# The projection pass turns its normalised q and k tiles two tiles behind instead of one, on all engines, with one extra wait before the second half's row turns

A Trainium2 kernel in raw Bass, reviewed for correctness before it was run.

## The reference

~~~python
import math
import jax, jax.numpy as jnp
from jax import lax
import numpy as np
D_MODEL = 1024
BATCH = 1
SEQ = 2048
DEPTH = 1
DEC_BATCH = 8
DEC_SEQ = 4
PAST_LEN = 512
PAGE_SIZE = 128
H_A = 4
DH_A = 64
DV_A = 2 * DH_A
W_A = H_A * DV_A
H_B = 8
DH_B = 64
W_B = H_B * DH_B
Q_BLOCK = 128
EPS = 1e-6
NEG_INF = -1e30
FORGET_BIAS = 3.0
_SIZES = (2 * H_A * DH_A, 2 * H_A * DH_A, W_A, W_A, W_B, W_B, W_B, H_B, W_B, D_MODEL, D_MODEL)
D_IN = sum(_SIZES)
kernel_name = 'diff_fox_gated_hybrid_step'
def _rms(x):
    xf = x.astype(jnp.float32)
    return (xf * lax.rsqrt(jnp.mean(xf * xf, axis=-1, keepdims=True) + EPS)).astype(x.dtype)
def _alibi_slopes():
    return jnp.asarray(2.0 ** (-8.0 * np.arange(1, H_A + 1) / H_A), jnp.float32)
def _lambda_init(layer):
    return 0.8 - 0.6 * math.exp(-0.3 * layer)
def _layer_inputs(x, c, w_ada, b_ada, w_in, b_f, g_q_a, g_k_a, g_q_b, g_k_b):
    B, T, _ = x.shape
    shift, scale, gate_res = jnp.split(jax.nn.silu(c) @ w_ada + b_ada, 3, axis=-1)
    h = _rms(x) * (1 + scale[:, None, :]) + shift[:, None, :]
    z = h @ w_in
    q_a, k_a, v_a, gate_a, q_b, k_b, v_b, f_b, gate_b, m_a, m_b = jnp.split(
        z, np.cumsum(_SIZES)[:-1].tolist(), axis=-1)
    q_a = _rms(q_a.reshape(B, T, 2, H_A, DH_A)) * g_q_a
    k_a = _rms(k_a.reshape(B, T, 2, H_A, DH_A)) * g_k_a
    v_a = v_a.reshape(B, T, H_A, DV_A)
    q_b = _rms(q_b.reshape(B, T, H_B, DH_B)) * g_q_b
    k_b = _rms(k_b.reshape(B, T, H_B, DH_B)) * g_k_b
    v_b = v_b.reshape(B, T, H_B, DH_B)
    logf = jax.nn.log_sigmoid((f_b + b_f).astype(jnp.float32))
    return q_a, k_a, v_a, gate_a, q_b, k_b, v_b, logf, gate_b, m_a, m_b, gate_res
def _diff_attn(q, k, v, q_pos, k_pos, slopes, lam):
    s = jnp.einsum('bqmhd,bkmhd->bmhqk', q, k, preferred_element_type=jnp.float32) * (DH_A ** -0.5)
    dist = (q_pos[:, None] - k_pos[None, :]).astype(jnp.float32)
    s = jnp.where(dist >= 0, s - slopes[:, None, None] * dist, NEG_INF)
    p = jax.nn.softmax(s, axis=-1)
    p = p[:, 0] - lam * p[:, 1]
    return jnp.einsum('bhqk,bkhd->bqhd', p.astype(v.dtype), v)
def _forgetting_attn(q, k, v, F_q, F_k, q_pos, k_pos):
    s = jnp.einsum('bqhd,bkhd->bhqk', q, k, preferred_element_type=jnp.float32) * (DH_B ** -0.5)
    s = s + jnp.swapaxes(F_q, 1, 2)[..., :, None] - jnp.swapaxes(F_k, 1, 2)[..., None, :]
    s = jnp.where(q_pos[:, None] >= k_pos[None, :], s, NEG_INF)
    p = jax.nn.softmax(s, axis=-1)
    return jnp.einsum('bhqk,bkhd->bqhd', p.astype(v.dtype), v)
def _prompt_mix(q_a, k_a, v_a, q_b, k_b, v_b, logf, slopes, lam):
    B, T = q_a.shape[:2]
    F = jnp.cumsum(logf, axis=1)
    k_pos = jnp.arange(T, dtype=jnp.int32)
    def block(i):
        start = i * Q_BLOCK
        q_pos = start + jnp.arange(Q_BLOCK, dtype=jnp.int32)
        qa = lax.dynamic_slice_in_dim(q_a, start, Q_BLOCK, axis=1)
        qb = lax.dynamic_slice_in_dim(q_b, start, Q_BLOCK, axis=1)
        Fq = lax.dynamic_slice_in_dim(F, start, Q_BLOCK, axis=1)
        return (_diff_attn(qa, k_a, v_a, q_pos, k_pos, slopes, lam),
                _forgetting_attn(qb, k_b, v_b, Fq, F, q_pos, k_pos))
    o_a, o_b = lax.map(block, jnp.arange(T // Q_BLOCK, dtype=jnp.int32))
    o_a = jnp.moveaxis(o_a, 0, 1).reshape(B, T, H_A, DV_A)
    o_b = jnp.moveaxis(o_b, 0, 1).reshape(B, T, H_B, DH_B)
    return o_a, o_b
def _gather_pages(pool, page_table):
    g = pool[page_table]
    return g.reshape(g.shape[0], g.shape[1] * g.shape[2], *g.shape[3:])
def _sample_mix(q_a, k_a, v_a, q_b, k_b, v_b, logf, pool_a_k, pool_a_v, pool_b_k, pool_b_v,
                pool_b_logf, page_table, slopes, lam):
    T = q_a.shape[1]
    ka = jnp.concatenate([_gather_pages(pool_a_k, page_table), k_a], axis=1)
    va = jnp.concatenate([_gather_pages(pool_a_v, page_table), v_a], axis=1)
    kb = jnp.concatenate([_gather_pages(pool_b_k, page_table), k_b], axis=1)
    vb = jnp.concatenate([_gather_pages(pool_b_v, page_table), v_b], axis=1)
    F_past = jnp.cumsum(_gather_pages(pool_b_logf, page_table).astype(jnp.float32), axis=1)
    F_new = F_past[:, -1:, :] + jnp.cumsum(logf, axis=1)
    F_k = jnp.concatenate([F_past, F_new], axis=1)
    past = ka.shape[1] - T
    q_pos = past + jnp.arange(T, dtype=jnp.int32)
    k_pos = jnp.arange(past + T, dtype=jnp.int32)
    o_a = _diff_attn(q_a, ka, va, q_pos, k_pos, slopes, lam)
    o_b = _forgetting_attn(q_b, kb, vb, F_new, F_k, q_pos, k_pos)
    return o_a, o_b
def _merge(x, o_a, o_b, gate_a, gate_b, m_a, m_b, gate_res, g_sub_a, w_out_a, w_out_b, w_o, lam_init):
    B, T = x.shape[:2]
    o_a = _rms(o_a) * g_sub_a * (1.0 - lam_init)
    y_a = (o_a.reshape(B, T, W_A) * jax.nn.silu(gate_a)) @ w_out_a
    y_b = (o_b.reshape(B, T, W_B) * jax.nn.silu(gate_b)) @ w_out_b
    y = (jax.nn.sigmoid(m_a) * y_a + jax.nn.sigmoid(m_b) * y_b) @ w_o
    return x + gate_res[:, None, :] * y
def setup_inputs(seed: int = 0) -> dict:
    key = jax.random.key(seed)
    ks = jax.random.split(key, 32)
    n_pages = PAST_LEN // PAGE_SIZE
    n_used = DEC_BATCH * n_pages
    n_pool = n_used + (n_used + 3) // 4
    def nrm(k, shape, s=1.0):
        return s * jax.random.normal(k, shape, jnp.float32)
    return {
        'x_prompt': nrm(ks[0], (BATCH, SEQ, D_MODEL)),
        'x_sample': nrm(ks[1], (DEC_BATCH, DEC_SEQ, D_MODEL)),
        'cache_a_k': nrm(ks[2], (DEPTH, n_pool, PAGE_SIZE, 2, H_A, DH_A)),
        'cache_a_v': nrm(ks[3], (DEPTH, n_pool, PAGE_SIZE, H_A, DV_A)),
        'cache_b_k': nrm(ks[4], (DEPTH, n_pool, PAGE_SIZE, H_B, DH_B)),
        'cache_b_v': nrm(ks[5], (DEPTH, n_pool, PAGE_SIZE, H_B, DH_B)),
        'cache_b_logf': jax.nn.log_sigmoid(FORGET_BIAS + nrm(ks[6], (DEPTH, n_pool, PAGE_SIZE, H_B))),
        'page_table': jax.random.permutation(ks[7], n_pool)[:n_used].reshape(DEC_BATCH, n_pages).astype(jnp.int32),
        'c_prompt': nrm(ks[8], (BATCH, D_MODEL)),
        'c_sample': nrm(ks[9], (DEC_BATCH, D_MODEL)),
        'w_ada': nrm(ks[10], (DEPTH, D_MODEL, 3 * D_MODEL), D_MODEL ** -0.5),
        'b_ada': nrm(ks[11], (DEPTH, 3 * D_MODEL), 0.1),
        'w_in': nrm(ks[12], (DEPTH, D_MODEL, D_IN), D_MODEL ** -0.5),
        'b_f': FORGET_BIAS + nrm(ks[13], (DEPTH, H_B), 0.5),
        'g_q_a': 1.0 + nrm(ks[14], (DEPTH, DH_A), 0.02),
        'g_k_a': 1.0 + nrm(ks[15], (DEPTH, DH_A), 0.02),
        'g_q_b': 1.0 + nrm(ks[16], (DEPTH, DH_B), 0.02),
        'g_k_b': 1.0 + nrm(ks[17], (DEPTH, DH_B), 0.02),
        'lambda_q1': nrm(ks[18], (DEPTH, DH_A), 0.1),
        'lambda_k1': nrm(ks[19], (DEPTH, DH_A), 0.1),
        'lambda_q2': nrm(ks[20], (DEPTH, DH_A), 0.1),
        'lambda_k2': nrm(ks[21], (DEPTH, DH_A), 0.1),
        'g_sub_a': 1.0 + nrm(ks[22], (DEPTH, DV_A), 0.02),
        'w_out_a': nrm(ks[23], (DEPTH, W_A, D_MODEL), W_A ** -0.5),
        'w_out_b': nrm(ks[24], (DEPTH, W_B, D_MODEL), W_B ** -0.5),
        'w_o': nrm(ks[25], (DEPTH, D_MODEL, D_MODEL), D_MODEL ** -0.5),
    }
def reference(x_prompt, x_sample, cache_a_k, cache_a_v, cache_b_k, cache_b_v, cache_b_logf, page_table,
              c_prompt, c_sample, w_ada, b_ada, w_in, b_f, g_q_a, g_k_a, g_q_b, g_k_b,
              lambda_q1, lambda_k1, lambda_q2, lambda_k2, g_sub_a, w_out_a, w_out_b, w_o):
    slopes = _alibi_slopes()
    xp, xs = x_prompt, x_sample
    st = {n: [] for n in ('kap', 'vap', 'kbp', 'vbp', 'lfp', 'kas', 'vas', 'kbs', 'vbs', 'lfs')}
    for l in range(DEPTH):
        lam_init = _lambda_init(l)
        lam = (jnp.exp(jnp.sum(lambda_q1[l].astype(jnp.float32) * lambda_k1[l].astype(jnp.float32)))
               - jnp.exp(jnp.sum(lambda_q2[l].astype(jnp.float32) * lambda_k2[l].astype(jnp.float32)))
               + lam_init)
        proj = (w_ada[l], b_ada[l], w_in[l], b_f[l], g_q_a[l], g_k_a[l], g_q_b[l], g_k_b[l])
        out = (g_sub_a[l], w_out_a[l], w_out_b[l], w_o[l], lam_init)
        q_a, k_a, v_a, ga, q_b, k_b, v_b, lf, gb, ma, mb, gr = _layer_inputs(xp, c_prompt, *proj)
        o_a, o_b = _prompt_mix(q_a, k_a, v_a, q_b, k_b, v_b, lf, slopes, lam)
        xp = _merge(xp, o_a, o_b, ga, gb, ma, mb, gr, *out)
        st['kap'].append(k_a); st['vap'].append(v_a); st['kbp'].append(k_b)
        st['vbp'].append(v_b); st['lfp'].append(lf)
        q_a, k_a, v_a, ga, q_b, k_b, v_b, lf, gb, ma, mb, gr = _layer_inputs(xs, c_sample, *proj)
        o_a, o_b = _sample_mix(q_a, k_a, v_a, q_b, k_b, v_b, lf, cache_a_k[l], cache_a_v[l], cache_b_k[l],
                               cache_b_v[l], cache_b_logf[l], page_table, slopes, lam)
        xs = _merge(xs, o_a, o_b, ga, gb, ma, mb, gr, *out)
        st['kas'].append(k_a); st['vas'].append(v_a); st['kbs'].append(k_b)
        st['vbs'].append(v_b); st['lfs'].append(lf)
    return (xp, xs,
            jnp.stack(st['kap']), jnp.stack(st['vap']), jnp.stack(st['kbp']), jnp.stack(st['vbp']), jnp.stack(st['lfp']),
            jnp.stack(st['kas']), jnp.stack(st['vas']), jnp.stack(st['kbs']), jnp.stack(st['vbs']), jnp.stack(st['lfs']))
_drawn_inputs = setup_inputs
def setup_inputs(seed=0):
    import zlib
    import numpy as np
    out = dict(_drawn_inputs(seed))
    spreads = {}
    factors = {'cache_b_logf': 4.401,
     'g_q_a': 8.0,
     'g_k_a': 3.031,
     'g_q_b': 8.0,
     'g_k_b': 2.83,
     'lambda_q2': 5.886,
     'lambda_k2': 4.073,
     'g_sub_a': 8.0}
    for name, (base, spread) in spreads.items():
        noise = np.random.default_rng([zlib.crc32(name.encode()), seed]).standard_normal(out[name].shape)
        drawn = base * np.exp(spread * noise) if base else spread * noise
        out[name] = __import__('jax').numpy.asarray(drawn.astype(out[name].dtype))
    for name, factor in factors.items():
        out[name] = (out[name] * factor).astype(out[name].dtype)
    return out
~~~

## The kernel before

This version passed the check below.

Parts that the change does not touch are left out, as marked.

~~~python
from contextlib import ExitStack
import numpy as np
import concourse.bass as bass
from concourse import mybir
P = 128
F32 = mybir.dt.float32
F32R = mybir.dt.float32r
BF16 = mybir.dt.bfloat16
I32 = mybir.dt.int32
ALU = mybir.AluOpType
ACT = mybir.ActivationFunctionType
AX = mybir.AxisListType
ds = bass.ds
D = 1024
KD = D // P
SEQ = 2048
NB, NT = 8, 4
SR = NB * NT
HA, HB, DH, DVA = 4, 8, 64, 128
W = 512
NPG, PG = 4, 128
PAST = NPG * PG
TILES = SEQ // P
HALF = TILES // 2
GROUP = 4
NU = 2 * HA + HB
EPS = 1e-6
NEG = -1e30
LAM_INIT = 0.8 - 0.6
POS = 6
SLOPES = [2.0 ** (-8.0 * (h + 1) / HA) for h in range(HA)]
C_QA, C_KA, C_VA, C_GA = 0, W, 2 * W, 3 * W
C_QB, C_KB, C_VB, C_F = 4 * W, 5 * W, 6 * W, 7 * W
C_GB = C_F + HB
C_M = C_GB + W
# ... lines 36 to 45 left out
def program(nc, t):
    with ExitStack() as ctx:
# ... lines 48 to 51 left out
        with ExitStack() as c3:
            first_buffers(k, c3)
            with ExitStack() as raw:
                k.w_raw = raw.enter_context(nc.sbuf_tensor("w_raw", [P, KD, 512], F32, side="right"))
                with ExitStack() as c2:
                    k.h_hi = c2.enter_context(nc.sbuf_tensor("h_hi", [P, KD, HALF * P], F32R))
                    k.h_lo = c2.enter_context(nc.sbuf_tensor("h_lo", [P, KD, HALF * P], F32R))
# ... lines 59 to 77 left out
def tools(k, ctx, tag):
    nc = k.nc
    def sb(name, shape, dt=F32):
        return ctx.enter_context(nc.sbuf_tensor(f"{tag}_{name}", shape, dt))
    def ps(name, shape, dt=F32):
        return ctx.enter_context(nc.psum_tensor(f"{tag}_{name}", shape, dt))
    def sem(name):
        k.sems.append(nc.alloc_semaphore(f"{tag}_{name}"))
# ... lines 86 to 93 left out
def persistent(k):
# ... lines 95 to 97 left out
    def dram(name, shape, dt=F32):
        return nc.dram_tensor(f"scratch_{name}", shape, dt, kind="Internal").ap()
# ... lines 100 to 132 left out
def head(k):
    nc, t = k.nc, k.t
    RING, NG, NC = 3, HALF // GROUP, NB + 1
    GRING = 2 * RING
    CB = 512
# ... lines 138 to 142 left out
    N = NG * KD
    with ExitStack() as ctx:
# ... lines 145 to 168 left out
        w_used, one_added, ada_done, ada_turned, mod_done, gate_used, gate_done, wf_high = (
            sem(n) for n in ("w_used", "one_added", "ada_done", "ada_turned", "mod_done", "gate_used", "gate_done", "wf_high"))
        ss_done, mean_done, rstd_done, xn_done, turned, hf_done, hi_act, hi_dve, lo_done = (
            sem(n) for n in ("ss_done", "mean_done", "rstd_done", "xn_done", "turned", "hf_done", "hi_act", "hi_dve", "lo_done"))
        def gate_w(kt):
            place = kt % GRING
            return w[:, (KD - RING + place // 2) % RING, (place % 2) * D:(place % 2 + 1) * D]
        with nc.Block() as block:
# ... lines 177 to 232 left out
            def _(act):
# ... lines 234 to 243 left out
                for n in range(NG * GROUP):
# ... lines 245 to 247 left out
                    if n:
                        act.wait_ge(ss_done, n)
                    a.activation(junk[:], x[:, g, j, :], ACT.Square, accum_out=ss[:, g, j:j + 1]).then_inc(ss_done, 1)
                act.wait_ge(xs_loaded, 16)
                act.wait_ge(ss_done, NG * GROUP)
                a.activation(junk[SR:2 * SR, :], xs, ACT.Square, accum_out=ss_s).then_inc(ss_done, 1)
                act.wait_ge(dots_done, 1)
                a.activation(exps[:], dots[:], ACT.Exp).then_inc(exps_done, 1)
# ... lines 256 to 266 left out
            def _(dve):
# ... lines 268 to 278 left out
                for g in range(NG):
                    dve.wait_ge(ss_done, (g + 1) * GROUP)
                    v.tensor_scalar(rstd[:, g, :], ss[:, g, :], 1.0 / D, EPS, ALU.mult, ALU.add).then_inc(mean_done, 1)
                    dve.wait_ge(rstd_done, g + 1)
                    for j in range(GROUP):
                        last = v.tensor_scalar(x[:, g, j, :], x[:, g, j, :], rstd[:, g, j:j + 1], None, ALU.mult)
                    last.then_inc(xn_done, 1)
                dve.wait_ge(ss_done, NG * GROUP + 1)
                v.tensor_scalar(rstd_s, ss_s, 1.0 / D, EPS, ALU.mult, ALU.add).then_inc(mean_done, 1)
                dve.wait_ge(rstd_done, NG + 1)
# ... lines 289 to 507 left out
def later_rows(k, ctx, ps):
# ... lines 509 to 517 left out
    e.loaded = [sem("loaded0"), sem("loaded1")]
    (e.raw_loaded, e.ss_done, e.mean_done, e.rstd_done, e.xn_done, e.turned, e.hf_done, e.hi_act, e.hi_dve, e.lo_done) = (
        sem(n) for n in ("raw_loaded", "ss_done", "mean_done", "rstd_done", "xn_done", "turned", "hf_done", "hi_act",
                         "hi_dve", "lo_done"))
    return e
later_on_act = lambda n: n % 3 == 0
later_act_high = lambda n: sum(later_on_act(x) for x in range(n + 1))
later_dve_high = lambda n: sum(not later_on_act(x) for x in range(n + 1))
def later_load(k, e, sp, g):
    rows = k.t["x_prompt"][0].rearrange("(g t p) d -> g p t d", t=GROUP, p=P)
    sp.dma_start(e.x[g], rows[HALF // GROUP + g]).then_inc(e.loaded[g], 16)
def later_weights(k, e, sp):
    sp.wait_ge(e.turned, KD)
    for kt, rows in enumerate(weight_rows(k, C_VA)):
        sp.dma_start(k.w_raw[:, kt, :], rows).then_inc(e.raw_loaded, 16)
def later_squares(k, e, act, g):
    act.wait_ge(e.loaded[g], 16)
    for j in range(GROUP):
        if j:
            act.wait_ge(e.ss_done, GROUP * g + j)
        k.nc.scalar.activation(e.junk, e.x[g][:, j, :], ACT.Square, accum_out=e.ss[:, g, j:j + 1]).then_inc(e.ss_done, 1)
def later_mean(k, e, dve, g):
    dve.wait_ge(e.ss_done, GROUP * (g + 1))
    k.nc.vector.tensor_scalar(e.rstd[:, g, :], e.ss[:, g, :], 1.0 / D, EPS, ALU.mult, ALU.add).then_inc(e.mean_done, 1)
def later_root(k, e, pool, g):
    pool.wait_ge(e.mean_done, g + 1)
    k.nc.gpsimd.tensor_tensor(e.rstd[:, g, :], e.rstd[:, g, :], k.neg_half[:, 0:GROUP], ALU.pow).then_inc(e.rstd_done, 1)
def later_scaled(k, e, dve, g):
    dve.wait_ge(e.rstd_done, g + 1)
    for j in range(GROUP):
        last = k.nc.vector.tensor_scalar(e.x[g][:, j, :], e.x[g][:, j, :], e.rstd[:, g, j:j + 1], None, ALU.mult)
    last.then_inc(e.xn_done, 1)
def later_turn(k, e, pe, n):
    g, kt = n // KD, n % KD
    if kt == 0:
        pe.wait_ge(e.xn_done, g + 1)
    if n >= 2:
        pe.wait_ge(e.hf_done, n - 1)
        if later_on_act(n - 2):
            pe.wait_ge(e.hi_act, later_act_high(n - 2))
    for j in range(GROUP):
        last = k.nc.tensor.transpose(e.ps[:, n % 2, j * P:(j + 1) * P], e.x[g][:, j, kt * P:(kt + 1) * P], k.ident[:])
    last.then_inc(e.turned, 1)
def later_high(k, e, act, n):
    g, kt = n // KD, n % KD
    cols, src = slice(g * 512, (g + 1) * 512), e.ps[:, n % 2, :]
    sc, sh = k.scaleT[:, kt, SR:SR + 1], k.shiftT[:, kt, SR:SR + 1]
    act.wait_ge(e.turned, n + 1)
    if n >= 2:
        act.wait_ge(e.lo_done, n - 1)
    k.nc.scalar.activation(e.hf[:, n % 2, :], src, ACT.Identity, scale=sc, bias=sh).then_inc(e.hf_done, 1)
    if later_on_act(n):
        k.nc.scalar.activation(k.h_hi[:, kt, cols], src, ACT.Identity, scale=sc, bias=sh).then_inc(e.hi_act, 1)
def later_low(k, e, dve, n):
    g, kt = n // KD, n % KD
    cols = slice(g * 512, (g + 1) * 512)
    hi, lo = k.h_hi[:, kt, cols], k.h_lo[:, kt, cols]
    dve.wait_ge(e.hf_done, n + 1)
    if later_on_act(n):
        dve.wait_ge(e.hi_act, later_act_high(n))
    else:
        k.nc.vector.tensor_copy(hi, e.hf[:, n % 2, :]).then_inc(e.hi_dve, 1)
        dve.wait_ge(e.hi_dve, later_dve_high(n))
    k.nc.vector.tensor_tensor(lo, e.hf[:, n % 2, :], hi.bitcast(F32), ALU.subtract).then_inc(e.lo_done, 1)
def split_product(nc, out, left, right, terms, first=True, last=True):
    for n, (lt, rt) in enumerate(terms):
        ins = nc.tensor.matmul(out, left(*lt), right(*rt), start=first and n == 0, stop=last and n == len(terms) - 1)
    return ins
HI, LO = 0, 1
# ... lines 587 to 598 left out
def forget_buffers(k, ctx):
    sb, _, sem = tools(k, ctx, "forget")
    ALL = TILES + 1
# ... lines 602 to 667 left out
def forget_rows_high(k, f, act, ps):
    act.wait_ge(f.turned, 1)
    k.nc.scalar.activation(f.rows[HI][:], ps[:, 2 * P:4 * P].rearrange("p (g c) -> p g c", g=2), ACT.Copy).then_inc(f.hi_done, 1)
def forget_rows_low(k, f, dve, ps):
    dve.wait_ge(f.hi_done, 1)
    k.nc.vector.tensor_tensor(f.rows[LO][:], ps[:, 2 * P:4 * P].rearrange("p (g c) -> p g c", g=2), f.rows[HI][:].bitcast(F32), ALU.subtract).then_inc(f.lo_done, 1)
def forget_store(k, f, sp):
    t = k.t
    sp.wait_ge(f.logf_done, 1)
    sp.dma_start(t["logf_prompt"].rearrange("(t p) h -> p t h", p=P), k.logf[:, 0:TILES, :]).then_inc(f.stored, 16)
    sp.dma_start(t["logf_sample"], k.logf[0:SR, TILES, :]).then_inc(f.stored, 16)
    sp.wait_ge(f.bias_done, 2)
    sp.dma_start(k.bias_col.rearrange("u p t -> p u t"), f.bias_c[:]).then_inc(f.stored, 16)
    sp.wait_ge(f.lo_done, 1)
    for part in (HI, LO):
        sp.dma_start(k.bias_row[part].rearrange("(g r) p -> r g p", g=2), f.rows[part][:].bitcast(F32)).then_inc(f.stored, 16)
def project(k, half):
    nc, t = k.nc, k.t
    T = HALF + half
    R = 4 if T % 2 == 0 else 3
    row0 = half * HALF * P
    w_in = t["w_in"][0]
    g_names = ("g_q_a", "g_k_a", "g_q_b", "g_k_b")
    chunks = [("v", 0, C_VA), ("v", 1, C_VB), ("k", 0, C_KA), ("k", 1, C_KB), ("q", 0, C_QA), ("q", 1, C_QB)]
    if half == 0:
        chunks = [("raw", 0, C_GA), ("raw", 1, C_GB)] + chunks
    NM = 0 if half else 4
    tiles = [(c, j, kind, b) for c, (kind, b, _) in enumerate(chunks) for j in range(T)]
    M0 = NM * T
    def rows_of(j):
        return P if j < HALF else SR
    def dram_rows(ap, j):
        r = row0 + j * P if j < HALF else SEQ
        return ap[r:r + rows_of(j)]
    def out_rows(name, j):
        if j < HALF:
            r = row0 + j * P
            return t[f"{name}_prompt"][r:r + P, :]
        return t[f"{name}_sample"]
    turned_tiles = [n for n, (_, _, kind, _) in enumerate(tiles) if kind in "qk"]
    turn_index = {n: i for i, n in enumerate(turned_tiles)}
    parts_index = {n: i for i, n in enumerate(x for x in turned_tiles if tiles[x][1] < HALF)}
    v_index = {n: i for i, n in enumerate(n for n, (_, j, kind, _) in enumerate(tiles) if kind == "v" and j < HALF)}
    dve_tiles = [n for n, (_, _, kind, _) in enumerate(tiles) if kind in "qk"]
    dve_before = {n: sum(x <= n for x in dve_tiles) for n in range(-2, len(tiles))}
    stored_before, seen = [], [NM * T // R + 1] * R
    for n, (_, _, kind, _) in enumerate(tiles):
        stored_before.append(list(seen))
        if kind != "q":
            seen[n % R] += 1
    assert M0 % R == 0
    with ExitStack() as ctx:
        sb, ps, sem = tools(k, ctx, f"proj{half}")
        w_raw = k.w_raw
        w_parts = k.gate_w.parts if half else [[first_places(k)[part], sb(n, [P, KD, 512], F32R)[:]] for part, n in ((HI, "w_hi"), (LO, "w_lo"))]
# ... lines 723 to 740 left out
        LAST = (len(chunks) - 1) * T
# ... lines 742 to 758 left out
        with nc.Block() as block:
            def store_parts(sp, n):
                _, j, kind, b = tiles[n]
                i, r = parts_index[n], row0 + j * P
                sp.wait_ge(t_done, turn_index[n] + 1)
                for part, dst in zip(turned_parts, (k.q_hi, k.q_lo) if kind == "q" else (k.k_hi, k.k_lo)):
                    sp.dma_start(dst[4 * b:4 * b + 4, :, r:r + P].rearrange("u p r -> p u r"),
                                 part[:, i % 2, :, :].bitcast(F32)).then_inc(parts_stored[i % 2], 16)
            def turned_high(act, n):
                i = parts_index[n]
                act.wait_ge(turned, turn_index[n] + 1)
                if i >= 2:
                    act.wait_ge(parts_stored[i % 2], 32 * (i // 2))
                else:
                    act.wait_ge(v_stored[i], 32 * len(range(i, len(v_index), 2)))
                nc.scalar.activation(turned_parts[HI][:, i % 2, :, :], ps_t[:, turn_index[n] % 2, :, :],
                                     ACT.Copy).then_inc(t_hi_done, 1)
            def turned_low(dve, n):
                _, j, kind, b = tiles[n]
                q = turn_index[n]
                if n in parts_index:
                    i = parts_index[n]
                    dve.wait_ge(t_hi_done, i + 1)
                    nc.vector.tensor_tensor(turned_parts[LO][:, i % 2, :, :], ps_t[:, q % 2, :, :],
# ... lines 783 to 802 left out
            def _(sp):
# ... lines 804 to 824 left out
                            sp.dma_start(dram_rows(k.mixes, j)[:, ds(i * 1024 + c * 512, 512)],
                                         out[0:rows_of(j), n % R, :]).then_inc(stored[n % R], 16)
                if NM:
                    with sp.Fori(0, NM // 2) as i:
                        mixes(i)
                for n, (c, j, kind, b) in enumerate(tiles):
                    pn = rows_of(j)
                    src = out[0:pn, n % R, :]
                    if kind == "raw":
                        sp.wait_ge(z_read, M0 + n + 1 + R)
                        sp.dma_start(dram_rows(k.gates, j)[:, b * W:(b + 1) * W], src).then_inc(stored[n % R], 16)
                    elif kind == "v":
                        sp.wait_ge(z_read, M0 + n + 1 + R)
                        sp.dma_start(out_rows("v_ab"[0:2] + "ab"[b], j), src).then_inc(stored[n % R], 16)
                        if n in v_index:
                            i, r = v_index[n], row0 + j * P
                            sp.wait_ge(v_lo_done, i + 1)
                            for part, dst in zip(v_parts, (k.v_hi, k.v_lo)):
                                sp.dma_start(dst[r:r + P, b * W:(b + 1) * W], part[:, i % 2, :].bitcast(F32)).then_inc(v_stored[i % 2], 16)
                    else:
                        sp.wait_ge(norm_done, dve_before[n])
                        if kind == "k":
                            sp.dma_start(out_rows("k_" + "ab"[b], j), src).then_inc(stored[n % R], 16)
                    if half and n == 2:
                        sp.dma_start(bias.b_f[:], t["b_f"].to_broadcast([P, HB])).then_inc(bias.loaded, 16)
                    if half and n == 18:
                        forget_store(k, bias, sp)
                    if n - 1 in parts_index:
                        store_parts(sp, n - 1)
                    if half == 0 and n == LAST - 3:
                        sp.wait_ge(w_split, (NM + len(chunks)) * KD)
                        later_load(k, later, sp, 0)
                        sp.wait_ge(side.stored, (2 * POS + 1) * 16)
                        later_load(k, later, sp, 1)
                    if half and c + 1 == len(chunks) and j < KD:
                        sp.wait_ge(z_done, c * T)
                        load_gate_w(k, sp, 0, j)
                    if c + 2 < len(chunks) and 2 * j < KD:
                        col = chunks[c + 2][2]
                        for kt in range(2 * j, 2 * j + 2):
                            load_w(NM + c + 2, kt, slice(col, col + 512))
                if len(tiles) - 1 in parts_index:
                    store_parts(sp, len(tiles) - 1)
                if half == 0:
                    later_weights(k, later, sp)
                for s in range(R):
                    sp.wait_ge(stored[s], 16 * seen[s])
                for s in range(2):
                    sp.wait_ge(parts_stored[s], 32 * len(range(s, len(parts_index), 2)))
                    sp.wait_ge(v_stored[s], 32 * len(range(s, len(v_index), 2)))
                if half:
                    sp.wait_ge(bias.stored, 80)
                else:
                    sp.wait_ge(side.stored, (2 * POS + 1) * 16)
                    sp.wait_ge(later.raw_loaded, 16 * KD)
            @block.scalar
            def _(act):
                act.sem_inc(z_read, R)
                def keep_w(c, par, at):
                    act.wait_ge(w_split, c * KD + KD)
                    for part in (HI, LO):
                        act.dma_start(k.w_split[at, part].rearrange("o p a n -> p o a n"),
                                      w_parts[part][par].unsqueeze(1).bitcast(F32)).then_inc(w_stored[par], 16)
                def mixes(i):
                    for n in range(2 * T):
                        pn = rows_of(n % T)
                        if n % T == 0:
                            keep_w(i * 2 + n // T, n // T, ds(i * 2 + n // T, 1))
                        act.wait_ge(z_done, i * (2 * T) + (n + 1))
                        act.wait_ge(stored[n % R], 16 * (i * (2 * T // R) + (n // R + 1)))
# ... lines 895 to 898 left out
                for n, (c, j, kind, b) in enumerate(tiles):
# ... lines 900 to 916 left out
                    elif kind == "v":
                        act.wait_ge(stored[n % R], 16 * stored_before[n][n % R])
                        if n - R in v_index:
                            act.wait_ge(v_lo_done, v_index[n - R] + 1)
                        if j == HALF:
                            nc.scalar.activation(k.v_s[0:SR, b, :], src, ACT.Copy)
                        else:
                            i = v_index[n]
                            if i >= 2:
                                act.wait_ge(v_stored[i % 2], 32 * (i // 2))
                            nc.scalar.activation(v_parts[HI][:, i % 2, :], src, ACT.Copy)
                        nc.scalar.activation(out[0:pn, n % R, :], src, ACT.Copy).then_inc(z_read, 1)
                    else:
                        if n >= 2 and dve_before[n - 2]:
                            act.wait_ge(norm_done, dve_before[n - 2])
                        nc.scalar.activation(z_sb[0:pn, n % 2, :], src, ACT.Copy)
                        nc.scalar.activation(sq[0:pn, n % 2, :], src, ACT.Square).then_inc(z_read, 1)
                    if half == 0 and n == 2:
                        side_rows_store(k, side, act)
                    if half == 0 and n == 40:
                        side_store(k, side, act)
                    if half == 0 and n in (LAST - 1, LAST + 3):
                        later_squares(k, later, act, n // LAST)
                    if half and n == 5:
                        forget_logs(k, bias, act)
                    if half and n == 14:
                        forget_rows_high(k, bias, act, ps_f)
                    if n - 1 in parts_index:
                        turned_high(act, n - 1)
                if half == 0:
                    for x in range(6, 8):
                        later_high(k, later, act, x)
                if len(tiles) - 1 in parts_index:
                    turned_high(act, len(tiles) - 1)
                if half == 0:
                    for x in range(8, 16):
                        later_high(k, later, act, x)
            @block.vector
            def _(dve):
                step = Tally(norm_steps)
                def split(c, par, kt):
                    dve.wait_ge(w_loaded[kt], 16 * (c + 1))
                    step.inc(nc.vector.tensor_copy(w_parts[HI][par][:, kt, :], w_raw[:, kt, :]))
                    step.wait(dve)
                    nc.vector.tensor_tensor(w_parts[LO][par][:, kt, :], w_raw[:, kt, :],
                                            w_parts[HI][par][:, kt, :].bitcast(F32), ALU.subtract).then_inc(w_split, 1)
                for kt in range(KD):
                    split(0, 0, kt)
                dve.wait_ge(f_made, 1)
                for g, cols in enumerate(f_cols):
                    last = nc.vector.tensor_copy(fT[:, cols], z[0:HB, g, 0:cols.stop - cols.start])
                last.then_inc(f_copied, 1)
                if NM:
                    for kt in range(KD):
                        split(1, 1, kt)
                    with dve.Fori(1, NM // 2) as i:
                        step = Tally(norm_steps, 2 * KD * i)
                        for c in range(2):
                            dve.wait_ge(z_done, i * (2 * T) + (c - 1) * T)
                            dve.wait_ge(w_stored[c], i * 32)
                            for kt in range(KD):
# ... lines 978 to 992 left out
                for n, (c, j, kind, b) in enumerate(tiles):
# ... lines 994 to 1000 left out
                    if kind in "qk":
                        dve.wait_ge(z_read, M0 + n + 1 + R)
                        dve.wait_ge(stored[n % R], 16 * stored_before[n][n % R])
                        if n - R in turn_index:
                            dve.wait_ge(turned, turn_index[n - R] + 1)
                        dst = out[0:pn, n % R, :]
                        zi, si = z_sb[0:pn, n % 2, :], sq[0:pn, n % 2, :]
                    if n in v_index:
                        i = v_index[n]
                        dve.wait_ge(z_read, M0 + n + 1 + R)
                        if i >= 2:
                            dve.wait_ge(v_stored[i % 2], 32 * (i // 2))
                        nc.vector.tensor_tensor(v_parts[LO][:, i % 2, :], out[:, n % R, :], v_parts[HI][:, i % 2, :].bitcast(F32),
                                                ALU.subtract).then_inc(v_lo_done, 1)
                    if kind in "qk":
                        step.inc(nc.vector.reduce_sum(ss[0:pn, :], si.rearrange("p (u d) -> p u d", d=DH), AX.X))
                        step.wait(dve)
                        nc.vector.tensor_scalar(rstd[0:pn, :], ss[0:pn, :], 1.0 / DH, EPS, ALU.mult, ALU.add).then_inc(mean_done, 1)
                    if half == 0 and n == 20:
                        side_spread(k, side, dve)
                    if half == 0 and n in (LAST, LAST + 4):
                        later_mean(k, later, dve, n // (LAST + 4))
                    if half == 0 and n in (LAST + 1, LAST + 5):
                        later_scaled(k, later, dve, n // (LAST + 5))
                    if half and n == 4:
                        forget_add(k, bias, dve)
                    if half and n == 7:
                        forget_subtract(k, bias, dve)
                    if half and n == 10:
                        forget_sums(k, bias, dve, ps_f)
                    if half and n == 16:
                        forget_rows_low(k, bias, dve, ps_f)
                    if n - 1 in turn_index:
                        turned_low(dve, n - 1)
                    if c + 1 < len(chunks) and 2 * j < KD:
                        if j == 0 and M0 + c:
                            dve.wait_ge(z_done, M0 + c * T)
                        if j == 0 and half == 0 and NM + c - 1 < 6:
                            dve.wait_ge(w_stored[(NM + c - 1) % 2], 32 * ((NM + c - 1) // 2 + 1))
                        for kt in range(2 * j, 2 * j + 2):
                            split(NM + c + 1, (NM + c + 1) % 2, kt)
                    if kind in "qk":
                        z3 = zi.rearrange("p (u d) -> p u d", d=DH)
                        dve.wait_ge(rstd_done, turn_index[n] + 1)
                        step.inc(nc.vector.tensor_tensor(z3, z3, rstd[0:pn, :].unsqueeze(2).to_broadcast([pn, 8, DH]), ALU.mult))
                        step.wait(dve)
                        gain = gains[0:pn, 2 * b + (kind == "k"), :].unsqueeze(1).to_broadcast([pn, 8, DH])
                        nc.vector.tensor_tensor(dst.rearrange("p (u d) -> p u d", d=DH), z3, gain, ALU.mult).then_inc(norm_done, 1)
                if half == 0:
                    for x in range(6, 8):
                        later_low(k, later, dve, x)
                if len(tiles) - 1 in turn_index:
                    turned_low(dve, len(tiles) - 1)
                if half == 0:
                    for x in range(8, 16):
                        later_low(k, later, dve, x)
            @block.tensor
            def _(pe):
                for g, cols in enumerate(f_cols):
                    last = split_product(nc, z[0:HB, g, 0:cols.stop - cols.start], lambda part, kt: wf_parts[part][:, kt, :],
                                         lambda part, kt: h_cols(part, kt, g), three_terms(range(KD)))
                last.then_inc(f_made, 1)
                pe.wait_ge(f_copied, 1)
                for j in range(T):
                    last = nc.tensor.transpose(ps_f[0:rows_of(j), j * HB:(j + 1) * HB], fT[:, j * P:j * P + rows_of(j)], k.ident[0:HB, 0:HB])
                last.then_inc(f_done, 1)
                def tile(par, j, bank):
                    if j == HALF:
                        for last in sampled_product(k, z[:, bank, :], lambda kt: (k.hs_pair[:, kt, :], k.hs_pair[:, kt, 0:SR]), lambda part, kt: w_parts[part][par][:, kt, :], range(KD)):
                            pass
                        last.then_inc(z_done, 1)
                        return
                    split_product(nc, z[0:rows_of(j), bank, :], lambda part, kt: hT(part, kt, j),
                                  lambda part, kt: w_parts[part][par][:, kt, :],
                                  three_terms(range(KD))).then_inc(z_done, 1)
                def turn(n):
                    pn = rows_of(tiles[n][1])
                    q = turn_index[n]
                    pe.wait_ge(norm_done, dve_before[n])
                    if q >= 2:
                        pe.wait_ge(t_done, q - 1)
                    for p in range(4):
                        last = nc.tensor.transpose(ps_t[:, q % 2, p, 0:pn], out[0:pn, n % R, p * P:(p + 1) * P],
                                                   k.ident[0:pn, 0:pn])
                    last.then_inc(turned, 1)
                def mixes(i):
                    for c in range(2):
                        pe.wait_ge(w_split, i * (2 * KD) + (c + 1) * KD)
                        for j in range(T):
                            n = c * T + j
                            pe.wait_ge(z_read, i * (2 * T) + (n + 1))
                            tile(c, j, n % R)
                if NM:
                    with pe.Fori(0, NM // 2) as i:
                        mixes(i)
                for n, (c, j, kind, b) in enumerate(tiles):
                    if j == 0:
                        pe.wait_ge(w_split, (NM + c + 1) * KD)
                    pe.wait_ge(z_read, M0 + n + 1)
                    tile((NM + c) % 2, j, n % R)
                    if half and n == 9:
                        forget_products(k, bias, pe, ps_f)
                    if half and n == 13:
                        forget_turn(k, bias, pe, ps_f)
                    if n - 1 in turn_index:
                        turn(n - 1)
                    if half == 0 and n > LAST + 3:
                        for x in range(2):
                            later_turn(k, later, pe, 2 * (n - LAST - 4) + x)
                if half == 0:
                    for x in range(8, 10):
                        later_turn(k, later, pe, x)
                if len(tiles) - 1 in turn_index:
                    turn(len(tiles) - 1)
                if half == 0:
                    for x in range(10, 16):
                        later_turn(k, later, pe, x)
def a_pair(ap):
    return ap[0:2 * HA].rearrange("(m h) d s -> h d m s", m=2)
def first_buffers(k, ctx):
    sb = lambda name, shape, dt=F32R: ctx.enter_context(k.nc.sbuf_tensor(f"first_{name}", shape, dt, side="right"))
    k.first_km, k.first_v = sb("km", [P, 2, SEQ]), sb("v", [P, 2, TILES, DVA])
    k.first_bias = sb("bias", [P, TILES], F32)
def first_places(k):
    return k.first_km[:].rearrange("p m (a n) -> p (m a) n", n=512), k.first_v[:].rearrange("p s (a t) c -> p (s a) (t c)", t=4)
def att_buffers(k, ctx):
    _, _, sem = tools(k, ctx, "map")
    sb = lambda name, shape, dt: ctx.enter_context(k.nc.sbuf_tensor(f"map_{name}", shape, dt, side="right"))
    a = Store()
    a.q2 = sb("q2", [P, 2, SEQ], F32R)
    a.qm = sb("qm", [P, 2, SEQ], F32R)
    a.k2 = [sb("k2_0", [P, 2, SEQ], F32R)]
    q2, qm, k2 = (x[:].rearrange("p m s -> p (m s)") for x in (a.q2, a.qm, a.k2[0]))
    a.km, a.v_hi, a.v_lo = [k.first_km[:]], [k.first_v[:, HI, :, :]], [k.first_v[:, LO, :, :]]
    a.bias = [k.first_bias[:]]
    a.max_q2, a.max_k2, a.max_qm = q2, k2, qm
    a.max_km = [x[:, 3 * 1024:4 * 1024] for x in (q2, qm, k2)]
    a.max_q, a.max_k = ([sem(f"max_{n}{s}") for s in range(3)] for n in "qk")
    a.q_in = [sem(f"q_in{g}") for g in range(TILES // GROUP)]
    a.k_in, a.v_in, a.b_in, a.b_v_in = ([sem(f"{n}{s}") for s in range(2)] for n in ("k_in", "v_in", "b_in", "b_v_in"))
    a.ones_in = [sem("ones_in0"), sem("ones_in1")]
    k.att = a
def head_buffers(k, ctx, head_ctx):
    a = k.att
    sb = lambda ctx, name, shape, dt=F32R: ctx.enter_context(k.nc.sbuf_tensor(f"head_{name}", shape, dt, side="right"))
# ... lines 1146 to 1200 left out
UNITS = [m * HA + h for h in range(HA) for m in range(2)] + list(range(2 * HA, NU))
RING = 3
# ... lines 1203 to 1226 left out
def gates_and_maxima(k):
    nc, t, a, gw = k.nc, k.t, k.att, k.gate_w
    T, row0 = HALF + 1, HALF * P
    AQ, AB, NA = DH + POS, DH + 2, 2 * HA
    tiles = [(c, j) for c in range(len(gw.chunks)) for j in range(T)]
    NZ = len(tiles)
    before = [0]
# ... lines 1234 to 1237 left out
    NT_, PER = len(tasks), 8 * len(segments)
    NTA = NA * PER
    SLOTS = 3
# ... lines 1241 to 1243 left out
    START, TAIL = 12.0, 5
# ... lines 1245 to 1255 left out
    R = 3
    with ExitStack() as ctx:
# ... lines 1258 to 1272 left out
        with nc.Block() as block:
            @block.sync
            def _(sp):
# ... lines 1276 to 1282 left out
                for n, (c, j) in enumerate(tiles):
                    if n:
                        store(n - 1)
                    while ahead < len(loads):
                        what, x = loads[ahead]
                        free = (q_free if what == "q" else k_free)[x - RING] if x >= RING else 0
# ... lines 1289 to 1293 left out
                        ahead += 1
                    if c + 1 < len(gw.chunks) and j < KD:
                        if c and j == 0:
                            sp.wait_ge(z_done, c * T)
                        load_gate_w(k, sp, c + 1, j)
                    if n == NZ - TAIL:
                        assert ahead == len(loads) and upto[n - 1] == NT_
                        sp.wait_ge(s_done, NT_)
                        load_k2(k, sp, 0)
# ... lines 1303 to 1305 left out
                for s in range(R):
                    sp.wait_ge(stored[s], 16 * len(range(s, NZ, R)))
            @block.scalar
            def _(act):
# ... lines 1310 to 1461 left out
def attention_a(k):
# ... lines 1463 to 1465 left out
    NGR = TILES // GROUP
    steps = [(h, g, kt) for h in range(HA) for g in range(NGR) for kt in (*range(4 * g, 4 * g + 4), *range(4 * g))]
    N, NH = len(steps), len(steps) // HA
    AHEAD, PR, CR, HR, LATE = 3, 4, 3, 4, 2
    PLACES = 3
# ... lines 1471 to 1476 left out
    AUG = DH + 2
    with ExitStack() as ctx:
# ... lines 1479 to 1491 left out
        with nc.Block() as block:
            @block.sync
            def _(sp):
# ... lines 1495 to 1502 left out
                for e in ends:
                    h, g, _ = steps[e]
                    G = group_of(e)
# ... lines 1506 to 1533 left out
            def _(act):
# ... lines 1535 to 1540 left out
                def take(m):
                    G = group_of(m)
# ... lines 1543 to 1562 left out
            def _(dve):
# ... lines 1564 to 1586 left out
                def finish(m):
                    G = group_of(m)
# ... lines 1589 to 1603 left out
            def _(pe):
# ... lines 1605 to 1622 left out
                def turn(m):
                    G = group_of(m)
# ... lines 1625 to 1630 left out
                for n, (h, g, kt) in enumerate(steps):
# ... lines 1632 to 1638 left out
                    G = group_of(n)
# ... lines 1640 to 1649 left out
def attention_b(k):
# ... lines 1651 to 1653 left out
    NGR = TILES // GROUP
    steps = [(u, g, kt) for u in range(HB) for g in range(NGR) for kt in (4 * g, 4 * g + 2, *range(0, 4 * g, 2))]
    N, NS = len(steps), len(steps) // HB
    AHEAD, PLACES, PR, HR, LATE, OR = 2, 3, 4, 4, 1, 8
    AUG = DH + 4
# ... lines 1659 to 1662 left out
    with ExitStack() as ctx:
# ... lines 1664 to 1676 left out
        with nc.Block() as block:
            @block.sync
            def _(sp):
# ... lines 1680 to 1685 left out
                for e in ends:
                    G = group_of(e)
# ... lines 1688 to 1702 left out
            def _(act):
                def take(m):
                    G = group_of(m)
# ... lines 1706 to 1723 left out
            def _(dve):
# ... lines 1725 to 1735 left out
                def finish(m):
                    G = group_of(m)
# ... lines 1738 to 1752 left out
            def _(pe):
# ... lines 1754 to 1776 left out
                def turn(m):
                    G = group_of(m)
# ... lines 1779 to 1809 left out
SMP = {}
# ... lines 1811 to 1813 left out
NSMP = max(b for _, b in SMP.values())
# ... lines 1815 to 1824 left out
def out_weights(k, ctx):
# ... lines 1826 to 1828 left out
    w.parts = [ctx.enter_context(nc.sbuf_tensor(f"wo_{n}", [P, 2, W // P, D], F32R, side="right")) for n in ("hi", "lo")]
    w.raw = ctx.enter_context(nc.sbuf_tensor("wo_raw", [P, 2, D], F32, side="right"))
# ... lines 1831 to 1845 left out
CACHES = (("cache_a_k", "m h d"), ("cache_b_k", "h d"), ("cache_a_v", "h d"), ("cache_b_v", "h d"))
def page_buffers(k, ctx):
    c = Store()
    c.kv = [[ctx.enter_context(k.nc.sbuf_tensor(f"smp_{n}0", [P, NPG, W], F32)) for n in ("k_a", "k_b", "v_a", "v_b")]]
    c.kv_in = [[k.nc.alloc_semaphore(f"smp_kv_in0_{n}") for n in range(4)]]
# ... lines 1851 to 1858 left out
def merge_buffers(k, ctx):
    _, _, sem = tools(k, ctx, "mrg")
    sb = lambda name, shape, dt=F32: ctx.enter_context(k.nc.sbuf_tensor(f"mrg_{name}", shape, dt, side="right"))
# ... lines 1862 to 1927 left out
def sample(k):
    nc, t = k.nc, k.t
    KEYS = PAST + SR
    TURNS = NB // 2
    GROUPS = [(e, c, slice(SR * (2 * e + c), SR * (2 * e + c) + SR)) for e in range(2) for c in range(2)]
    with ExitStack() as ctx:
# ... lines 1934 to 1962 left out
        S = {n: sem(n) for n in names}
# ... lines 1964 to 2207 left out
def merge(k):
    nc, t = k.nc, k.t
    KW = W // P
    x_in = {P: t["x_prompt"][0], SR: t["x_sample"].rearrange("b t d -> (b t) d")}
    with ExitStack() as ctx:
# ... lines 2213 to 2228 left out
        S = m.S | {n: sem(n) for n in names}
        w_slots = [w_raw[:, 0, :], w_raw[:, 1, :], x, out]
        NW = len(w_slots)
# ... lines 2232 to 2455 left out
INPUTS = ["x_prompt", "x_sample", "cache_a_k", "cache_a_v", "cache_b_k", "cache_b_v", "cache_b_logf", "page_table",
          "c_prompt", "c_sample", "w_ada", "b_ada", "w_in", "b_f", "g_q_a", "g_k_a", "g_q_b", "g_k_b",
          "lambda_q1", "lambda_k1", "lambda_q2", "lambda_k2", "g_sub_a", "w_out_a", "w_out_b", "w_o"]
OUTPUTS = [("y_prompt", (1, SEQ, D)), ("y_sample", (NB, NT, D)),
# ... lines 2460 to 2465 left out
def declare(nc, arrays):
    t = {n: nc.dram_tensor(f"in_{n}", a.shape, mybir.dt.from_np(a.dtype), kind="ExternalInput").ap()
         for n, a in arrays.items()}
    for name, shape in OUTPUTS:
        ap = nc.dram_tensor(f"out_{name}", shape, F32, kind="ExternalOutput").ap()
        rows = SEQ if name.endswith("prompt") else SR
        letters = "abcdef"[:len(shape)]
        lead = 2 if name[0] == "y" else 3
        t[name] = ap.rearrange(f"{' '.join(letters)} -> ({' '.join(letters[:lead])}) ({' '.join(letters[lead:])})")
# ... lines 2475 to 2485 left out
~~~

## The change

In `project`, each normalised q or k tile is transposed on TensorE and, if it is in `parts_index`, split into high and low parts by ScalarE and VectorE, and stored by the sync queue. This used to happen one tile behind the matmuls, so each engine waited on a norm that had only just finished. `BEHIND = 2` gives that chain one more tile of slack, with the tail loops draining the last two tiles. `later_turn` also waits for all the later rows' squares before its first transpose, because the shorter lag used to imply that order.

~~~diff
--- before.py
+++ after.py
@@ -548,8 +548,10 @@
         last = k.nc.vector.tensor_scalar(e.x[g][:, j, :], e.x[g][:, j, :], e.rstd[:, g, j:j + 1], None, ALU.mult)
     last.then_inc(e.xn_done, 1)
 def later_turn(k, e, pe, n):
     g, kt = n // KD, n % KD
+    if n == 0:
+        pe.wait_ge(e.ss_done, 2 * GROUP)
     if kt == 0:
         pe.wait_ge(e.xn_done, g + 1)
     if n >= 2:
         pe.wait_ge(e.hf_done, n - 1)
@@ -691,8 +693,9 @@
     chunks = [("v", 0, C_VA), ("v", 1, C_VB), ("k", 0, C_KA), ("k", 1, C_KB), ("q", 0, C_QA), ("q", 1, C_QB)]
     if half == 0:
         chunks = [("raw", 0, C_GA), ("raw", 1, C_GB)] + chunks
     NM = 0 if half else 4
+    BEHIND = 2
     tiles = [(c, j, kind, b) for c, (kind, b, _) in enumerate(chunks) for j in range(T)]
     M0 = NM * T
     def rows_of(j):
         return P if j < HALF else SR
@@ -848,10 +851,10 @@
                     if half and n == 2:
                         sp.dma_start(bias.b_f[:], t["b_f"].to_broadcast([P, HB])).then_inc(bias.loaded, 16)
                     if half and n == 18:
                         forget_store(k, bias, sp)
-                    if n - 1 in parts_index:
-                        store_parts(sp, n - 1)
+                    if n - BEHIND in parts_index:
+                        store_parts(sp, n - BEHIND)
                     if half == 0 and n == LAST - 3:
                         sp.wait_ge(w_split, (NM + len(chunks)) * KD)
                         later_load(k, later, sp, 0)
                         sp.wait_ge(side.stored, (2 * POS + 1) * 16)
@@ -862,10 +865,11 @@
                     if c + 2 < len(chunks) and 2 * j < KD:
                         col = chunks[c + 2][2]
                         for kt in range(2 * j, 2 * j + 2):
                             load_w(NM + c + 2, kt, slice(col, col + 512))
-                if len(tiles) - 1 in parts_index:
-                    store_parts(sp, len(tiles) - 1)
+                for n in range(len(tiles) - BEHIND, len(tiles)):
+                    if n in parts_index:
+                        store_parts(sp, n)
                 if half == 0:
                     later_weights(k, later, sp)
                 for s in range(R):
                     sp.wait_ge(stored[s], 16 * seen[s])
@@ -940,15 +944,16 @@
                     if half and n == 5:
                         forget_logs(k, bias, act)
                     if half and n == 14:
                         forget_rows_high(k, bias, act, ps_f)
-                    if n - 1 in parts_index:
-                        turned_high(act, n - 1)
+                    if n - BEHIND in parts_index:
+                        turned_high(act, n - BEHIND)
                 if half == 0:
                     for x in range(6, 8):
                         later_high(k, later, act, x)
-                if len(tiles) - 1 in parts_index:
-                    turned_high(act, len(tiles) - 1)
+                for n in range(len(tiles) - BEHIND, len(tiles)):
+                    if n in parts_index:
+                        turned_high(act, n)
                 if half == 0:
                     for x in range(8, 16):
                         later_high(k, later, act, x)
             @block.vector
@@ -1029,10 +1034,10 @@
                     if half and n == 10:
                         forget_sums(k, bias, dve, ps_f)
                     if half and n == 16:
                         forget_rows_low(k, bias, dve, ps_f)
-                    if n - 1 in turn_index:
-                        turned_low(dve, n - 1)
+                    if n - BEHIND in turn_index:
+                        turned_low(dve, n - BEHIND)
                     if c + 1 < len(chunks) and 2 * j < KD:
                         if j == 0 and M0 + c:
                             dve.wait_ge(z_done, M0 + c * T)
                         if j == 0 and half == 0 and NM + c - 1 < 6:
@@ -1048,10 +1053,10 @@
                         nc.vector.tensor_tensor(dst.rearrange("p (u d) -> p u d", d=DH), z3, gain, ALU.mult).then_inc(norm_done, 1)
                 if half == 0:
                     for x in range(6, 8):
                         later_low(k, later, dve, x)
-                if len(tiles) - 1 in turn_index:
-                    turned_low(dve, len(tiles) - 1)
+                for n in range(len(tiles) - BEHIND, len(tiles)):
+                    turned_low(dve, n)
                 if half == 0:
                     for x in range(8, 16):
                         later_low(k, later, dve, x)
             @block.tensor
@@ -1101,18 +1106,18 @@
                     if half and n == 9:
                         forget_products(k, bias, pe, ps_f)
                     if half and n == 13:
                         forget_turn(k, bias, pe, ps_f)
-                    if n - 1 in turn_index:
-                        turn(n - 1)
+                    if n - BEHIND in turn_index:
+                        turn(n - BEHIND)
                     if half == 0 and n > LAST + 3:
                         for x in range(2):
                             later_turn(k, later, pe, 2 * (n - LAST - 4) + x)
                 if half == 0:
                     for x in range(8, 10):
                         later_turn(k, later, pe, x)
-                if len(tiles) - 1 in turn_index:
-                    turn(len(tiles) - 1)
+                for n in range(len(tiles) - BEHIND, len(tiles)):
+                    turn(n)
                 if half == 0:
                     for x in range(10, 16):
                         later_turn(k, later, pe, x)
 def a_pair(ap):
~~~

## The check

The check is the build for the chip, then a run in the instruction-level simulator with its race detector on. The run must end, and the outputs must be finite and agree with the reference within bounds. The ways it can end:

A. it passes
B. a data race: two accesses to the same memory (SBUF, PSUM or DRAM) that nothing orders, a PSUM bank conflict among them
C. a semaphore race: a wait that different increments can meet, or an increment or clear that is not ordered with a wait and can change what the wait sees
D. deadlock or hang: instructions wait on each other for ever, whether the build finds the cycle, the simulator stops, or the run times out
E. NaN or inf turns up in an output or on the way
F. wrong values: finite, but they differ from the reference by more than the check allows
G. a read of memory that was never written or still holds another tile's data, or an access out of bounds
H. the build refuses the kernel: no space, an operand or instruction that the hardware rules do not allow, or a check of the builder such as low-precision accumulation
I. the chip stops the program with an error

## The review, before the run

Half 0 has T=8, R=4, 64 tiles and LAST=56. Half 1 has T=9, R=3, 54 tiles and LAST=45.

**`out` ring.** VectorE writes `out[n % R]`, and PE reads it in `turn(n)`. The rewrite is held by `dve.wait_ge(turned, turn_index[n - R] + 1)`. The tight case is R=3: VectorE at tile n needs `turn(n-3)`, which PE now issues in iteration n-1. That needs `norm_done` of n-3 and `t_done` of the turn two earlier, both in the past. The k store is covered by `stored`. No overlap and no cycle.

**`ps_t`, two banks.** PE waits `t_done >= q-1`, so the low split of q-2 has finished. That split waited for `t_hi_done`, so both readers are clear whatever the lag. The half 1 sampled tile has a turn but no parts entry. Its low step is mostly not shown, but the diff leaves it alone.

**`turned_parts`, two slots.** `turned_high` waits `parts_stored[i % 2] >= 32 * (i // 2)`, and two DMAs add 32 per use. For tile n-2, issued in ACT iteration n, this needs the stores of n-4, issued at SP iteration n-2. Those sit behind `norm_done` of n-2, which does not depend on that `turned_high`. The slots are shared with `v_parts`. The first two uses still wait for every v store: 32·8 = 256 per slot in half 1, where `v_index` has 16 entries.

**`z_sb`, `sq`, `ss`, `rstd`.** These are guarded by `norm_done` of n-2, `rstd_done` and the `step` waits. None of them used the turn lag.

**Steady-state cycle.**
- DVE n needs `t_hi_done` of n-2 from ACT n.
- ACT n needs `turned` of n-2 from PE n.
- PE n needs `norm_done` of n-2 from DVE n-2.

Every edge points back in time. SP n waits for norm n, which follows the low split of n-2, so `store_parts(n-2)` finds its count met.

**Least trusted place: the half 0 tail, where the later rows interleave.** With lag 1, PE 60 ran `turn(59)`. That implied norm 59, then the high split of 58, then `later_squares(1)` ahead of it on ACT. With lag 2, PE 60 runs `turn(58)`, which no longer implies those squares. `e.junk` is not shown and may share storage with `e.ps` or `e.hf`. The new `pe.wait_ge(e.ss_done, 2 * GROUP)` asks for 8, which is exactly 4+4 increments. It covers both cases, since `later_high(0)` waits for `e.turned >= 1`, which follows that wait.

The wait cannot hang. The squares are in ACT 59, and their load is issued at SP 53 after `side.stored`. Nothing there needs PE 60.

**Tail, step by step.**
- PE runs turns 58–61 in iterations 60–63 with `later_turn` 0–7, then 8, 9, turns 62 and 63, then 10–15.
- ACT and DVE match with steps 6, 7, tiles 62, 63, then 8–15. The in-loop steps 0–5 are not shown, but the tail's `range(6, 8)` fixes which ones they are.
- `later_turn(9)` needs `hf_done >= 8`, from `later_high(7)`, which needs `lo_done >= 6` from the in-loop low steps.
- `turned_high(63)` needs the stores of 61, which SP 63 issues after norm 63, itself after the low split of 61. There is no loop.

**`h_hi`/`h_lo` overwrites.** Group 0 columns belong to tiles j=0..3 (n=56..59), and the first `later_turn` still follows `tile(60)`. Group 1 starts after `tile(63)`.

**Weights.** `split`, `load_w` and `later_weights` wait on `z_done`, `w_split`, `w_loaded` and `e.turned >= KD`, all unchanged.

**Half 1.** Forget work on `ps_f` ends by DVE 16, and the first turn now comes at PE 20 after norm 18. The last tiles are 52 and the sampled 53; both are turned, and only 52 is stored, by the `parts_index` test.

**Indices and numerics.** For n=0 and 1, n-2 is negative and absent from the maps. The unconditional tail `turn` and `turned_low` only see q tiles. Arithmetic, shapes and dtypes are unchanged.

What remains is an ordering in the lines not shown that quietly leaned on the shorter lag.

A 0.88, B 0.05, C 0.01, D 0.03, E 0.005, F 0.01, G 0.005, H 0.005, I 0.005

Forecast: A.

## The result

The version passed the check. It also gave the right result on a Trainium2 chip.

## An earlier try

An earlier version of this change failed with a data race:

~~~text
PsumBankConflict: PSUM bank conflict (core 0): PE WRITE(proj0_ps_f) and the earlier Activation WRITE(proj0_ps_f) both use PSUM bank 6, partitions 0-31, and nothing orders them: the earlier instruction is Activation instruction #236 and engine PE is only synchronized with Activation instructions through #232. Two engines may not access one 2048-byte PSUM bank within the same 32-partition quadrant at the same time, reads included and whether or not their bytes overlap (here partitions 0-127 on Activation and 0-127 on PE): the bank is one single-ported RAM per partition and the hardware does not arbitrate. On trn2 the NEFF runs to completion and NRT reports TRAINIUM_NC_ERROR_TYPE_PSUM_COLLISION (NRT_EXEC_COMPLETED_WITH_ERR, code 1004), a colliding read can return corrupted data and a colliding Activation or DVE write is mostly dropped; measured for every pairing of a PE write, an Activation read or write and a DVE read or write in one block, clean across quadrants and across banks. Order the two with a semaphore wait, or put them on different banks. (neuron-cc's scheduler fences such pairs, in a pass concourse does not run; Tile serializes the accesses to each PSUM bank.)
[cut]
~~~

From that version to this one:

~~~diff
--- before.py
+++ after.py
@@ -543,18 +543,20 @@
     pool.wait_ge(e.mean_done, g + 1)
     k.nc.gpsimd.tensor_tensor(e.rstd[:, g, :], e.rstd[:, g, :], k.neg_half[:, 0:GROUP], ALU.pow).then_inc(e.rstd_done, 1)
 def later_scaled(k, e, dve, g):
     dve.wait_ge(e.rstd_done, g + 1)
     for j in range(GROUP):
         last = k.nc.vector.tensor_scalar(e.x[g][:, j, :], e.x[g][:, j, :], e.rstd[:, g, j:j + 1], None, ALU.mult)
     last.then_inc(e.xn_done, 1)
 def later_turn(k, e, pe, n):
     g, kt = n // KD, n % KD
+    if n == 0:
+        pe.wait_ge(e.ss_done, 2 * GROUP)
     if kt == 0:
         pe.wait_ge(e.xn_done, g + 1)
     if n >= 2:
         pe.wait_ge(e.hf_done, n - 1)
         if later_on_act(n - 2):
             pe.wait_ge(e.hi_act, later_act_high(n - 2))
     for j in range(GROUP):
         last = k.nc.tensor.transpose(e.ps[:, n % 2, j * P:(j + 1) * P], e.x[g][:, j, kt * P:(kt + 1) * P], k.ident[:])
     last.then_inc(e.turned, 1)
~~~

## Which parts matter

Each of these was run through the same check:

- the change without its part at lines 552 to 552 (from `if kt == 0:`) of the kernel before: failed with a data race ("PsumBankConflict: PSUM bank conflict (core 0): PE WRITE(proj0_ps_f) and the earlier Activation WRITE(proj0_ps_f) both use PSUM bank 6, partitions 0-31, and nothing orders them: the earlier instruction is Activation instruction #236 and engine PE is only synchronized with Activation instructions through #232. Two engines may not access one 2048-byte PSUM bank within the same 32-partition quadrant at the same time, reads included and whether or not their bytes overlap (here partitions 0-127 on Activation and 0-127 on PE): the bank is one single-ported RAM ")
- the change without its part at lines 866 to 945 (from `if len(tiles) - 1 in parts_index:`) of the kernel before: deadlocked ("DeadlockException: Deadlock detected! / simulate(): machine quiescent with 5 timeline(s) still parked — deadlock: /   core 0 I-1328: parked on SemWait { wait: SyncWait { sync_type: semaphore, id: 197, ant_name: Some("proj0_t_done"), wait_mode: sem_ge_imm, wait_value: Some(32), wait_reg: None }, receive_overhead_ns: 0 }")

## Why

**Second group's squares against the later rows' transposes.** The earlier try decides this one. Its report puts `PE WRITE(proj0_ps_f)` and an earlier `Activation WRITE(proj0_ps_f)` in PSUM bank 6, partitions 0-31, with nothing ordering them. Adding the wait to `later_turn` was the whole step to the version that passed, and leaving it out brings the same report back.

The order can be counted. In half 0 there are 8 chunks of 8 tiles, so `LAST` is 56. ScalarE runs `later_squares(..., 1)` in trip 59, before that trip's turned-high step. PE runs `later_turn(0)` in trip 60.

- **Lag of one.** PE trip 60 ran `turn(59)` before `later_turn(0)`, and it waits for norm 59. On VectorE, norm 59 stands behind the low split of 58. That split waits for `t_hi_done` of 58, which ScalarE issued in trip 59, after the squares. The chain ordered the squares without naming them.
- **Lag of two.** PE trip 60 runs `turn(58)`. Norm 58 stands behind the low split of 56, whose high split is in ScalarE trip 58, before the squares. The `xn_done` wait for `n == 0` covers group 0 only.

`pe.wait_ge(e.ss_done, 2 * GROUP)` asks for 8, and the two calls give 4 + 4. A value of `GROUP` would add nothing, because `xn_done` already implies it (not run). The buffer definitions are left out, so it is inferred that `e.junk` and `e.ps` lie in `ps_f`. The report and the cure fit that.

**The tail.** The second run without a part restores the sync tail and ScalarE's in-loop call, and keeps the new ScalarE tail. The code order is then:

- ScalarE: in trip 63 `turned_high(62)`, then in the tail `later_high(6)`.
- PE: in the tail `later_turn(8)`, `later_turn(9)`, then `turn(62)`.

ScalarE waits at `turned_high(62)` for `turned >= 31`, which `turn(62)` would give. PE stands before it, at `later_turn(8)`, waiting for `hf_done >= 7` from `later_high(6)`. That call lies behind ScalarE's own wait. The printed wait, `proj0_t_done` at 32, matches `store_parts(63)`: half 0 has 32 turned tiles, so `turn_index[63] + 1` is 32. The sync queue would thus be a victim of the cycle. The other four parked waits are not printed, so the cycle is read from the code.

That variant also never stores tile 62. Its final wait on slot 0, 32·16 = 512, would see 480 at most, a second hang waiting behind the first.

The passing version moves both engines together. ScalarE trip 63 runs `turned_high(61)`, served by `turn(61)` in PE trip 63. After the loops `later_high(6)` comes before `turned_high(62)`, so PE gets past `later_turn(8)`.

**Rings.** These waits name tiles or counts, so the order they enforce does not depend on the lag; that they can still be met was checked for a lag of two:

- `out`: `dve.wait_ge(turned, turn_index[n - R] + 1)`.
- The two `ps_t` banks: `pe.wait_ge(t_done, q - 1)`.
- `turned_parts`: `act.wait_ge(parts_stored[i % 2], 32 * (i // 2))`.

**Not settled.** No run shows whether the longer lag is faster. Nor does any show moving only one engine's call.

## On a chip

This version gave the right result on a Trainium2 chip, so little is open for it beyond speed, for which nothing is shown. No chip run of the earlier try is shown. The page "PSUM — Partial Sum Buffer" of the Trainium skill says the hardware does not arbitrate such a bank conflict, that a colliding ScalarE write, the kind reported here, is mostly dropped, and that colliding reads can return wrong data even without the error being raised near the edge of the overlap.

## The review in hindsight

The forecast was right. The deciding step was the half 0 tail. The review named it as the least trusted place and traced the old chain: "That implied norm 59, then the high split of 58, then `later_squares(1)` ahead of it on ACT." It saw that the new lag drops this chain, and checked that the added wait's 8 equals the 4 + 4 increments. The earlier try shows exactly that hole.

It left open whether `e.junk` shares storage with `e.ps` or `e.hf`. The report points to the first. The lines were left out, and it argued that the wait covers both.

The tail check was also the right one: engine by engine, it matched steps 6, 7, tiles 62, 63, then 8–15. The deadlocked variant breaks that matching between ScalarE and PE. The review did not spell out what a mismatch would do. No real flaw shows in its counts.

## What to carry to other kernels

When a pipeline stage is moved by one trip, list what its old waits implied about other work on the same engines. An order may have held only through a chain that ran through the moved stage. Replace a lost order with a wait that names the producer's count. Move the stage on every engine together, the drain after the loop included, and check that the orders in which the engines interleave it with the neighbouring work leave no cycle of waits. Such a cycle, as read from the code, deadlocked a variant of this kernel.
